# A change to a kernel

A Trainium2 kernel in Tile. Each change is traced through the code before it is run; then its result is given, and at the end why.

## The inputs

From the reference program:

~~~python
D_MODEL = 1024
BATCH = 1
SEQ = 1024
DEPTH = 1
GDN_HEADS = 4
GDN_HEAD_DIM = 128
GDN_WIDTH = GDN_HEADS * GDN_HEAD_DIM
GDN_CONV = 4
GDN_CHUNK = 64
NSA_Q_HEADS = 8
NSA_KV_HEADS = 2
NSA_HEAD_DIM = 64
NSA_WIDTH = NSA_Q_HEADS * NSA_HEAD_DIM
NSA_KV_WIDTH = NSA_KV_HEADS * NSA_HEAD_DIM
NSA_CMP_LEN = 32
NSA_CMP_STRIDE = 16
NSA_CMP_HIDDEN = 256
NSA_SEL_LEN = 64
NSA_TOPN = 16
NSA_WINDOW = 512
NSA_QBLOCK = 64
NSA_FORCE_SCORE = 1e4
NEG_INF = -1e30
MIX_WIDTH = GDN_WIDTH + NSA_WIDTH
IN_SIZES = (GDN_WIDTH, GDN_WIDTH, GDN_WIDTH, GDN_WIDTH, GDN_HEADS, GDN_HEADS,
            NSA_WIDTH, NSA_KV_WIDTH, NSA_KV_WIDTH, NSA_KV_WIDTH, NSA_KV_WIDTH,
            NSA_KV_WIDTH, NSA_KV_WIDTH, 3 * NSA_Q_HEADS)
IN_WIDTH = 4 * GDN_WIDTH + 2 * GDN_HEADS + NSA_WIDTH + 6 * NSA_KV_WIDTH + 3 * NSA_Q_HEADS
D_FF = 2816
LN_EPS = 1e-5
RMS_EPS = 1e-6
L2_EPS = 1e-6
DN_ALPHA = (2 * DEPTH) ** 0.25
DN_BETA = (8 * DEPTH) ** -0.25
~~~

The reference program's inputs, by name, type and shape:

~~~text
x: float32 [1, 1024, 1024]
ln1_g: float32 [1, 1024]
ln1_b: float32 [1, 1024]
ffn1_wg: float32 [1, 1024, 2816]
ffn1_wu: float32 [1, 1024, 2816]
ffn1_wd: float32 [1, 2816, 1024]
w_in: float32 [1, 1024, 3360]
gdn_conv_w: float32 [1, 4, 1536]
gdn_a_log: float32 [1, 4]
gdn_dt_bias: float32 [1, 4]
gdn_norm_w: float32 [1, 128]
nsa_cmp_pos_k: float32 [1, 32, 64]
nsa_cmp_pos_v: float32 [1, 32, 64]
nsa_cmp_k_w1: float32 [1, 2048, 256]
nsa_cmp_k_w2: float32 [1, 256, 64]
nsa_cmp_v_w1: float32 [1, 2048, 256]
nsa_cmp_v_w2: float32 [1, 256, 64]
w_out: float32 [1, 1024, 1024]
ln2_g: float32 [1, 1024]
ln2_b: float32 [1, 1024]
ffn2_wg: float32 [1, 1024, 2816]
ffn2_wu: float32 [1, 1024, 2816]
ffn2_wd: float32 [1, 2816, 1024]
ln3_g: float32 [1, 1024]
ln3_b: float32 [1, 1024]
~~~

## The kernel

This version passes the check below. Parts that the changes do not touch are left out, as marked.

~~~python
import itertools
import math
from contextlib import ExitStack
import concourse.bass as bass
import concourse.tile as tile
from concourse import mybir
from concourse._compat import with_exitstack
F32 = mybir.dt.float32
F32R = mybir.dt.float32r
BF16 = mybir.dt.bfloat16
U8 = mybir.dt.uint8
AF = mybir.ActivationFunctionType
ALU = mybir.AluOpType
AX = mybir.AxisListType
PSUM = bass.MemoryType.PSUM
P = 128
T = 1024
NT = T // P
D = 1024
ND = D // P
FF = 2816
NF = FF // P
ALPHA = 2.0 ** 0.25
LN_EPS = 1e-5
GH = 4
HQ = 8
DH = 64
NC = (T - 32) // 16 + 1
C_Z, C_B, C_NQ, C_KC, C_VC, C_KS, C_VS, C_KW, C_VW = 1536, 2048, 2056, 2568, 2696, 2824, 2952, 3080, 3208
IN_W = 3360
NEG = -1e30
class Ring:
    def __init__(self, *rooms):
        self.rooms = itertools.cycle(rooms)
    def tile(self, shape, dtype, name, **kw):
        pool, tag = next(self.rooms)
        return pool.tile(shape, dtype, name=name, tag=tag, **kw)
class Layer:
    def __init__(self, ctx, tc, dbg=()):
        self.ctx, self.tc, self.nc, self.dbg = ctx, tc, tc.nc, dbg
        self.dram = ctx.enter_context(tc.tile_pool(name="dram", bufs=1, space=bass.MemoryType.DRAM, reuse_waits="tile"))
        self.consts()
        self.big = ctx.enter_context(tc.tile_pool(name="big", bufs=1, reuse_waits="tile"))
    def consts(self):
        nc = self.nc
        c = self.ctx.enter_context(self.tc.tile_pool(name="const", bufs=1, reuse_waits="tile"))
        self.cpool = c
        warm = c.tile([P, 8], F32, name="mhalf", padded_shape=[P, 32])
        self.m_below = c.tile([P, P], BF16, name="m_below")
        self.ident = c.tile([P, P], F32, name="ident")
        nc.gpsimd.memset(self.ident, 0.0)
        nc.gpsimd.affine_select(self.ident, self.ident, pattern=[[-1, P]], compare_op=ALU.not_equal,
                                fill=1.0, base=0, channel_multiplier=1)
        def ramp(name, dtype, inside, fill, cmp, cm, step, t=None):
            t = c.tile([P, P], dtype, name=name) if t is None else t
            nc.gpsimd.memset(t, inside)
            nc.gpsimd.affine_select(t, t, pattern=[[step, P]], compare_op=cmp, fill=fill, base=0,
                                    channel_multiplier=cm)
            return t
        nc.gpsimd.memset(warm, 0.0)
        nc.scalar.activation(warm[:, 0:1], warm[:, 1:2], AF.Silu)
        with self.tc.tile_pool(name="wps", bufs=1, space=PSUM, reuse_waits="tile") as wps:
            pt = wps.tile([P, P], F32, name="warm")
            for _ in range(16):
                nc.tensor.transpose(pt, self.ident, self.ident)
        self.identb = c.tile([P, P], BF16, name="identb")
        nc.vector.tensor_copy(self.identb, self.ident)
        ramp("m_below", BF16, 0.0, NEG, ALU.is_ge, -1, 1, self.m_below)
        self.m_above = ramp("m_above", BF16, 0.0, NEG, ALU.is_ge, 1, -1)
        self.m_upto = ramp("m_upto", BF16, 0.0, NEG, ALU.is_gt, -1, 1)
        self.ut = ramp("ut", F32, 1.0, 0.0, ALU.is_ge, -1, 1)
        self.sl = ramp("sl", F32, 1.0, 0.0, ALU.is_gt, 1, -1)
        self.mhalf = warm
        nc.gpsimd.memset(self.mhalf, -0.5)
    def scratch(self, name, shape, dtype=F32):
        if name in self.dbg:
            return self.dbg[name]
        return self.dram.tile(shape, dtype, name=name)
    def split(self, hi, lo, src, hi_eng="act", lo_eng=None):
        nc = self.nc
        if hi_eng == "act":
            nc.scalar.copy(hi, src)
        else:
            nc.vector.tensor_copy(hi, src)
        (lo_eng or nc.vector).tensor_tensor(lo, src, hi, op=ALU.subtract)
    def rsqrt(self, out, src, scale, eps):
        nc = self.nc
        nc.vector.tensor_scalar(out, src, scale, eps, op0=ALU.mult, op1=ALU.add)
        n = out.shape[1]
        nc.gpsimd.tensor_tensor(out, out, self.mhalf[:, :n], op=ALU.pow)
    def alloc_xT(self):
        self.xh, self.xl = [[self.xp[2 * i + u].tile([P, ND, 512], F32R, name=n) for u in range(2)] for i, n in enumerate(("xh", "xl"))]
    def transpose_half(self, ps, half, finish):
        nc = self.nc
        for kc in range(ND):
            pt = ps.tile([P, 4, P], F32, name="tp")
            for j in range(4):
                nc.tensor.transpose(pt[:, j, :], self.acc[half * 4 + j][:, kc * P:(kc + 1) * P], self.ident)
            finish(kc, slice(half * 512, half * 512 + 512), pt.rearrange("p a b -> p (a b)"))
    def acc_tile(self, t, shape=None, dtype=F32):
        return self.big.tile(shape or [P, D], dtype, name="acc", tag=f"acc{t}")
    def parts_of(self, src, hi, lo, scale=None):
        nc = self.nc
        def job(raw, prep):
            nc.sync.dma_start(raw, src)
            for d, t in zip((hi, lo), prep(raw, scale)):
                nc.sync.dma_start(d, t.rearrange("p k f -> p (k f)").bitcast(F32))
        return job
    def columns(self, raw, vecs):
# ... lines 110 to 114 left out
        c = self.cpool.tile([P, n], F32, name="cols", padded_shape=[P, -(-n // 8) * 8])
        self.cols = [c[:, i * ND:(i + 1) * ND] for i in range(4)]
        self.cw, self.nw = c[:, 4 * ND:n - 1], c[:, n - 1:n]
        def finish(pp):
            nc.tensor.transpose(pp[:, :n], raw[:n], self.ident[:n, :n])
            nc.vector.tensor_copy(c, pp[:, :n])
        return finish
    def weights(self, w, col):
        nc = self.nc
        raw = self.raws.tile([P, ND, P], F32, "wraw")
        nc.sync.dma_start(raw, w[:, col:col + P].rearrange("(k p) f -> p k f", p=P))
        wh = self.his.tile([P, ND, P], F32R, "wh")
        wl = self.los.tile([P, ND, P], F32R, "wl")
        self.split(wh, wl, raw)
        return wh, wl
    def product(self, pool, name, wh, wl, halves=range(2), ps=None):
        nc, xh, xl = self.nc, self.xh, self.xl
        ps = ps or [pool.tile([P, 512], F32, name=name) for _ in range(2)]
        for half in halves:
            for kc in range(ND):
                for i, (ws, xs) in enumerate(((wh, xh), (wh, xl), (wl, xh))):
                    nc.tensor.matmul(ps[half], ws[:, kc, :], xs[half][:, kc, :], start=(kc == 0 and i == 0),
                                     stop=(kc == ND - 1 and i == 2))
        return ps
    def hidden(self, wg, wu, hd, cols, halves, rows, extra, jobs):
        nc, tc = self.nc, self.tc
        eng = mybir.EngineType
        h0, h1 = halves
        with ExitStack() as st:
            def pool(n, **kw):
                return st.enter_context(tc.tile_pool(name=n, reuse_waits="tile", **kw))
# ... lines 146 to 158 left out
            X = {}
            tt = nc.vector.tensor_tensor
            def ev(k=None, shape=[P, 512], dtype=F32):
                k = next(late["ev"]) if k is None else min(k, len(ep) - 1)
                return ep[k].tile(shape, dtype, name="ev")
            def bank(k=None):
                k = next(late["bk"]) if k is None else min(k, len(bp) - 1)
                return bp[k].tile([P, 512], F32, name="bk")
            def chunk(kh, kc, th):
                pt = bank()
                for j in range(4):
                    nc.tensor.transpose(pt[:, j * P:(j + 1) * P],
                                        self.acc[th * 4 + j][:, (4 * kh + kc) * P:(4 * kh + kc + 1) * P], self.ident)
                return pt
            def take(kh, kc, pt, out):
                if cols is None:
                    nc.scalar.copy(out, pt)
                else:
                    g, b = cols
                    nc.scalar.activation(out, pt, AF.Identity, bias=b[:, 4 * kh + kc:4 * kh + kc + 1],
                                         scale=g[:, 4 * kh + kc:4 * kh + kc + 1])
                return out
            def put(n, kc, src):
                h, l = X[n, 0][kc], X[n, 1][kc]
                nc.scalar.copy(h, src)
                tt(l, src, h.bitcast(F32), op=ALU.subtract)
            for n in ("t2", "t1", "x22", "x11", "x21"):
                for u in range(2):
                    t = xp[n].tile([P, 4, 512], F32R, name=f"{n}{u}")
                    X[n, u] = [t[:, kc, :] for kc in range(4)]
            def load(w, p, parts=1):
                raw = wring.tile([P, ND, 2 * P], F32, "wraw")
                src = w[:, 2 * p * P:2 * (p + 1) * P].rearrange("(k p) f -> p k f", p=P)
                n = ND // parts
                def part(i):
                    nc.sync.dma_start(raw[:, i * n:(i + 1) * n], src[:, i * n:(i + 1) * n])
                if parts == 1:
                    part(0)
                    return raw
                return raw, part
            def aside():
                t = wring.tile([P, 4, 512], F32, "xf")
                return [t[:, kc, :] for kc in range(4)]
            class Unit:
                def __init__(u, raw):
                    q = lambda i, j: raw[:, 4 * j:4 * j + 4, i * P:(i + 1) * P]
                    u.w11, u.w12, u.w21, u.w22 = q(0, 0), q(0, 1), q(1, 0), q(1, 1)
                    u.s, u.p, u.g, u.w = {}, {}, {}, {}
                    u.adder = nc.gpsimd
                def sum(u, n, a, b, o, e=None):
                    if n in u.s:
                        return
                    t = sp.tile([P, 4, P], F32, name="st")
                    (e or u.adder).tensor_tensor(t, a, b, op=o)
                    u.s[n] = t
                def prep(u, src, early=False, scale=None):
                    h, l = [ev(0, [P, 4, P], F32R) if early else op.tile([P, 4, P], F32R, name=n) for n in ("wh", "wl")]
                    if scale is None:
                        nc.scalar.copy(h, src)
                        nc.vector.tensor_tensor(l, src, h.bitcast(F32), op=ALU.subtract)
                    else:
                        nc.scalar.mul(h, src, scale)
                        nc.vector.scalar_tensor_tensor(l, src, scale, h.bitcast(F32), op0=ALU.mult, op1=ALU.subtract)
                    return h, l
                def mul(u, src, x):
                    return u.run(u.w.pop(x) if x in u.w else u.prep(src), x)
                def run(u, hl, x, k=None):
                    h, l = hl
                    ps = bank(k)
                    for kc in range(4):
                        for i, (w, v) in enumerate(((h, X[x, 0]), (h, X[x, 1]), (l, X[x, 0]))):
                            nc.tensor.matmul(ps, w[:, kc, :], v[kc], start=(kc == 0 and i == 0),
                                             stop=(kc == 3 and i == 2))
                    return ps
                def do(u, n):
                    add, sub = ALU.add, ALU.subtract
                    if n == 1:
                        u.sum(1, u.w21, u.w22, add)
# ... lines 237 to 276 left out
            class Gate(Unit):
                def done(u, i, j, t):
                    nc.scalar.activation(t, t, AF.Silu)
                    u.g[i, j] = t
            class Up(Unit):
                def done(u, i, j, t):
                    (nc.vector if u.f + 2 == NF else nc.gpsimd).tensor_tensor(t, t, u.gate.g[i, j], op=ALU.mult)
                    u.g[i, j] = t
                    if (i, j) != (0, 1):
                        u.store({(0, 0): 0, (1, 0): 1, (1, 1): 2}[i, j], t)
                def store(u, n, t):
                    (nc.gpsimd if u.f + 2 == NF else nc.sync).dma_start(hd[u.f // 2][n], t)
                def quarters(u):
                    a11, a12, a21, a22 = (u.g[i, j] for j in range(2) for i in range(2))
                    s1, s2, s4 = ev(), ev(), ev()
                    tt(s1, a21, a22, op=ALU.add)
                    u.store(3, s1)
                    tt(s2, s1, a11, op=ALU.subtract)
                    u.store(4, s2)
                    tt(s4, a12, s2, op=ALU.subtract)
                    u.store(6, s4)
                    tt(a21, a11, a21, op=ALU.subtract)
                    u.store(5, a21)
            rows(h0, 0)
# ... lines 301 to 312 left out
            v.gate, v.f = g, 0
            add, sub = ALU.add, ALU.subtract
            f11, f12 = [], aside()
            engines = {eng.DVE, eng.Activation, eng.Pool}
            if cols is None:
                engines.add(eng.PE)
            with tc.manual_schedule(engines=engines):
                def room(n, th):
                    for i in range(2):
                        ts = [self.acc_tile(self.slot[4 * th + 2 * i + k], [P, 2, 512], F32R) for k in range(2)]
                        X[n, i] = [ts[kc // 2][:, kc % 2, :] for kc in range(4)]
                c11 = []
                with tc.high_priority():
                    for kc in range(4):
                        pt = chunk(0, kc, h0)
                        f11.append(ev())
                        if cols is not None:
                            take(0, kc, pt, f11[kc])
                        put("x11", kc, pt if cols is None else f11[kc])
                        c11.append(pt)
                    if cols is not None:
                        nc.scalar.activation(self.cpool.tile([P, 1], F32, name="nmr", bufs=3), f11[3][:, 0:1], AF.Silu)
                        w1 = [u.prep(u.w11, True) for u in both]
                        for kc in range(4):
                            put("x21", kc, take(1, kc, chunk(1, kc, h0), f12[kc]))
                if cols is None:
                    w1 = [u.prep(u.w11) for u in both]
                    for kc in range(4):
                        take(0, kc, c11[kc], f11[kc])
                def sums(e=None):
                    for u in both:
                        u.sum(1, u.w21, u.w22, add, e)
                    for u in both:
                        u.sum(2, u.s[1], u.w11, sub, e)
                    for u in both:
                        u.sum(4, u.w12, u.s[2], sub, e)
                    for u in both:
                        u.sum(3, u.w11, u.w21, sub, e)
# ... lines 351 to 358 left out
                def firsts():
                    for u in both:
                        u.a = ev(1)
                        nc.scalar.copy(u.a, u.p[1])
# ... lines 363 to 366 left out
                T = []
                for kc in range(4):
# ... lines 369 to 371 left out
                    T.append(ev())
                    tt(T[kc], pt if cols is None else f12[kc], f11[kc], op=sub)
                    if cols is None:
                        take(0, kc, pt, f12[kc])
# ... lines 376 to 394 left out
                def ready(n, src, vals, between=None):
                    w = [g.prep(src(g))]
                    for kc in range(4):
                        put(n, kc, vals[kc])
                    if between is not None:
                        between()
                    return w + [v.prep(src(v))]
                def go(i, n, w, k=None):
                    for u, x in zip(both, w):
                        u.p[i] = u.run(x, n, k)
                def t3(kc):
                    tt(f12[kc], c22[kc], f12[kc], op=sub)
# ... lines 407 to 463 left out
    def ffn(self, wg, wu, wd, cols, halves, rows, extra, resid, name, tail=None, jobs=()):
        nc, tc = self.nc, self.tc
        NQ = NF // 2
        hd = self.scratch(name, [NQ, 7, P, 512])
        self.hidden(wg, wu, hd, cols, halves, rows, extra, list(jobs))
        with ExitStack() as st:
            def pool(n, **kw):
                return st.enter_context(tc.tile_pool(name=n, reuse_waits="tile", **kw))
# ... lines 472 to 486 left out
            for p in (10, 9, 8, 0, 1, 2, 3, 4, 5, 6, 7):
                pad = 0 if p < 10 else 512 if tail is not None else 2560
                tsum[p] = (tp if p > 7 else tq).tile([P, 512], F32, name="T", tag=f"T{p}", padded_shape=[P, 512 + pad])
            self.stats = sp.tile([P, NT, 2, 6], F32, name="dst")
            def raw(src):
                t = rring.tile([P, 512], F32, "raw")
                nc.sync.dma_start(t, src)
                return t
            def b(p, i, j):
                return raw(wd[(2 * p + i) * P:(2 * p + i + 1) * P, j * 512:j * 512 + 512])
            def right(n, p):
                if n == 1:
                    b11, b12 = b(p, 0, 0), b(p, 0, 1)
                    tt(tsum[p], b12, b11, op=ALU.subtract)
                    return b11
                if n == 6:
                    tt(tsum[p], b(p, 1, 1), tsum[p], op=ALU.subtract)
                    return tsum[p]
                if n == 5:
                    b22 = b(p, 1, 1)
                    tt(b22, b22, tsum[p], op=ALU.subtract)
                    return b22
                if n == 3:
                    b22 = b(p, 1, 1)
                    t3[p] = lp.tile([P, 512], F32, name="t3", tag=f"t3{p}")
                    tt(t3[p], b22, b(p, 0, 1), op=ALU.subtract)
                    return b22
                if n == 2:
                    b21 = b(p, 1, 0)
                    tt(tsum[p], tsum[p], b21, op=ALU.subtract)
                    return b21
                return t3[p] if n == 7 else tsum[p]
            slots = iter("EFBACDGH" + "ABCDGEFH" * 9)
            def operands(n, p):
                r = next(slots)
                ah, al, bh, bl = [where[r].tile([P, 512], F32R, name=k, tag=r + k) for k in ("ah", "al", "bh", "bl")]
                self.split(ah, al, raw(hd[p][{1: 0, 2: 1, 4: 2, 5: 3, 6: 4, 7: 5, 3: 6}[n]]))
                self.split(bh, bl, right(n, p))
                return ah, al, bh, bl
            def mul(ps, ops, t, start, stop):
                ah, al, bh, bl = ops
                for i, (a, w) in enumerate(((ah, bh), (ah, bl), (al, bh))):
                    nc.tensor.matmul(ps, a[:, t * P:(t + 1) * P], w, start=start and i == 0, stop=stop and i == 2)
            def banks():
                pd = next(pds)
                return [pd.tile([P, 512], F32, name="dn") for t in range(4)]
            def add(t, u, ps, k=c):
                cs = slice(u * 512, u * 512 + 512)
                nc.vector.scalar_tensor_tensor(acc[t][:, cs], ps, k, acc[t][:, cs], op0=ALU.mult, op1=ALU.add)
            def half_stats(t, u):
                nc.vector.bn_stats(self.stats[:, t, u, :], acc[t][:, u * 512:u * 512 + 512])
            def rows_of(j):
                return range(4 * halves[j], 4 * halves[j] + 4)
            def fetch(j, u, first):
                def each(p):
                    if p in range(first, first + 8, 2):
                        t = rows_of(j)[(p - first) // 2]
                        if t not in acc:
                            acc[t] = self.acc_tile(t)
                        ready(t, slice(u * 512, u * 512 + 512))
                return each
            def product(n, between=None):
                ps = banks()
                for p in range(NQ):
                    ops = operands(n, p)
                    for t in range(4):
                        mul(ps[t], ops, t, p == 0, p == NQ - 1)
                    if between is not None:
                        between(p)
                return ps
            def plus(t, u, src):
                cs = slice(u * 512, u * 512 + 512)
                tt(acc[t][:, cs], acc[t][:, cs], src, op=ALU.add)
            lo, hi = rows_of(0), rows_of(1)
            both = [lp.tile([P, 2, 512], F32, name="U", tag="y", bufs=4) for _ in range(2)]
            U = [both[t // 2][:, t % 2, :] for t in range(4)]
# ... lines 563 to 596 left out
            def last():
                for t in range(4):
                    for p in range(NQ - late, NQ):
                        mul(ps[t], ops[p], t, False, p == NQ - 1)
                    add(hi[t], 0, ps[t], -c)
                    half_stats(hi[t], 0)
                    done(hi[t])
            if tail is None:
                last()
            else:
                eng = mybir.EngineType
                with tc.manual_schedule(engines={eng.DVE, eng.Activation, eng.Pool}):
                    last()
    def ln_stats(self, src, st=None, eps=LN_EPS):
        nc, c = self.nc, self.cpool
        if st is None:
            st = c.tile([P, 2, 6], F32, name="bnst", bufs=2)
            for j in range(2):
                nc.vector.bn_stats(st[:, j, :], src[:, j * 512:(j + 1) * 512])
        mv = c.tile([P, 2], F32, name="mv", bufs=3)
        nc.vector.bn_aggr(mv, st)
        rstd = c.tile([P, 1], F32, name="rstd", bufs=3)
        self.rsqrt(rstd, mv[:, 1:2], 1.0, eps)
        return mv, rstd
    def bcast(self, sb, vec, name, scale=None, q=None):
        nc = self.nc
        t = sb.tile([P, D], F32, name=name, bufs=1)
        (q or nc.sync).dma_start(t, vec.partition_broadcast(P))
        if scale is not None:
            nc.scalar.mul(t, t, scale)
        return t
    def ln_rows(self, a, st=None, eps=LN_EPS):
        nc = self.nc
        mv, rstd = self.ln_stats(a, st, eps)
        nmr = self.cpool.tile([P, 1], F32, name="nmr", bufs=3)
        nc.vector.scalar_tensor_tensor(nmr, mv[:, 0:1], -1.0, rstd, op0=ALU.mult, op1=ALU.mult)
        def finish(out=a):
            nc.gpsimd.tensor_scalar(out, a, rstd, nmr, op0=ALU.mult, op1=ALU.add)
            return out
        return finish
    def ln_feed(self, half, ps, sb, g, b):
        nc = self.nc
        def finish(kc, cs, pt):
            xt = sb.tile([P, 512], F32, name="xt", tag="silu")
            nc.scalar.activation(xt, pt, AF.Identity, bias=b[:, kc:kc + 1], scale=g[:, kc:kc + 1])
            self.split(self.xh[half][:, kc, :], self.xl[half][:, kc, :], xt, "act" if kc % 2 else "dve")
        self.transpose_half(ps, half, finish)
# ... lines 644 to 651 left out
        def scale(t):
            a = self.acc[t]
            nc.vector.scalar_tensor_tensor(a, a, ALPHA, ga, op0=ALU.mult, op1=ALU.mult)
            nc.vector.scalar_tensor_tensor(a, ba, ALPHA, a, op0=ALU.mult, op1=ALU.add)
            nc.gpsimd.dma_start(self.x1[t * P:(t + 1) * P, :], a)
        return scale
    def ln_out(self, g, b, out, sb, eps):
        nc = self.nc
        gb, bb = self.bcast(sb, g, "gb", q=nc.gpsimd), self.bcast(sb, b, "bb", q=nc.gpsimd)
        def each(t):
            a = self.acc[t]
            y = sb.tile([P, D], F32, name="y", bufs=4)
            mv, rstd = self.ln_stats(a, self.stats[:, t], eps)
            nc.vector.scalar_tensor_tensor(y, a, mv[:, 0:1], gb, op0=ALU.subtract, op1=ALU.mult)
            for u in range(2):
                cs = slice(u * 512, u * 512 + 512)
                nc.vector.scalar_tensor_tensor(y[:, cs], y[:, cs], rstd, bb[:, cs], op0=ALU.mult, op1=ALU.add)
                nc.sync.dma_start(out[t * P:(t + 1) * P, cs], y[:, cs])
        return each
    def rows_to_cols(self, sb, ps, src, n, name):
        nc = self.nc
        raw = sb.tile([n, P], F32, name="r2c", padded_shape=[P, P])
        nc.sync.dma_start(raw, src)
        pp = ps.tile([P, 512], F32, name="pr")
        nc.tensor.transpose(pp[:, :n], raw, self.ident[:n, :n])
        t = sb.tile([P, n], F32, name=name, bufs=1, padded_shape=[P, -(-n // 32) * 32])
        nc.vector.tensor_copy(t, pp[:, :n])
        return t
    def conv_block(self, b, pp=None):
        nc, ps, sb, cw = self.nc, self.ps, self.sb, self.cw
        pp = pp or self.product(ps, "pr", *self.weights(self.w_in, b * P))
        xp = sb.tile([P, T + 3], F32, name="xp", padded_shape=[P, T + 64])
# ... lines 684 to 686 left out
        c = sb.tile([P, T], F32, name="cv", bufs=3)
        nc.vector.tensor_scalar(c, xp[:, 0:T], cw[:, b:b + 1], None, op0=ALU.mult)
        for j in range(1, 4):
            nc.vector.scalar_tensor_tensor(c, xp[:, j:j + T], cw[:, j * 12 + b:j * 12 + b + 1], c,
                                           op0=ALU.mult, op1=ALU.add)
        nc.scalar.activation(c, c, AF.Silu)
        nc.sync.dma_start(self.qkvT[b], c)
    def q_block(self, b):
        nc, ps, sb, w_in = self.nc, self.ps, self.sb, self.w_in
        pp = self.product(ps, "pr", *self.weights(w_in, C_NQ + b * P))
        qh = sb.tile([P, T], F32R, name="kh", tag="cv", bufs=3)
        ql = sb.tile([P, T], F32R, name="kl", tag="cv", bufs=3)
        for h in range(2):
            nc.scalar.mul(qh[:, h * 512:(h + 1) * 512], pp[h], DH ** -0.5)
            nc.vector.scalar_tensor_tensor(ql[:, h * 512:(h + 1) * 512], pp[h], DH ** -0.5, qh[:, h * 512:(h + 1) * 512].bitcast(F32),
                                           op0=ALU.mult, op1=ALU.subtract)
        for h in range(2):
            for u, q in enumerate((qh, ql)):
                nc.sync.dma_start(self.qd[2 * b + h, u * DH:(u + 1) * DH, :], q[h * DH:(h + 1) * DH, :].bitcast(F32))
    def k_block(self, br, col):
        nc, ps, sb, w_in = self.nc, self.ps, self.sb, self.w_in
        pp = self.product(ps, "pr", *self.weights(w_in, col))
        kh = sb.tile([P, T], F32R, name="kh", tag="cv", bufs=3)
        kl = sb.tile([P, T], F32R, name="kl", tag="cv", bufs=3)
        for h in range(2):
            self.split(kh[:, h * 512:(h + 1) * 512], kl[:, h * 512:(h + 1) * 512], pp[h])
        for i, kk in enumerate((kh, kl)):
            nc.sync.dma_start(self.kd[br, i], kk.bitcast(F32))
    def c_block(self, i, col):
        nc, ps, sb, w_in = self.nc, self.ps, self.sb, self.w_in
        pp = self.product(ps, "pr", *self.weights(w_in, col))
        kv = sb.tile([P, T], F32, name="kv", tag="cv", bufs=3)
        for h in range(2):
            nc.scalar.copy(kv[:, h * 512:(h + 1) * 512], pp[h])
        nc.sync.dma_start(self.cd[i], kv)
    def cmp_mlp(self, i, pos, w1, w2, is_v):
        nc, ps, sb, w_in = self.nc, self.ps, self.sb, self.w_in
        KC, VC = self.KC, self.VC
        B = sb.tile([P, 2, T + 16], F32, name="cB", bufs=1)
        src = self.cd[i].rearrange("(h d) t -> d h t", h=2)
# ... lines 727 to 731 left out
        w2s = sb.tile([P, 2, 2, DH], F32, name="w2s")
# ... lines 733 to 735 left out
        hid = sb.tile([P, 2, 2, DH], F32, name="hid")
        ph = [ps.tile([P, 512], F32, name="pr")[:, :P] for _ in range(2)]
        for j in range(16):
            if j % 4 == 0:
                w = self.raws.tile([P, 4, 256], F32, "w1")
                nc.sync.dma_start(w, w1[j * P:(j + 4) * P, :].rearrange("(j p) f -> p j f", p=P))
            xj = sb.tile([P, 2, DH], F32, name="xj", bufs=3)
# ... lines 743 to 747 left out
        for c in range(2):
            x = sb.tile([P, P], F32, name="gx", tag="r2c")
            nc.vector.tensor_copy(x, ph[c])
            u = sb.tile([P, P], F32, name="gu")
# ... lines 752 to 757 left out
        def finish():
            if not is_v:
                pk = ps.tile([P, 512], F32, name="pr")[:, :P]
# ... lines 761 to 764 left out
            else:
                nc.vector.memset(hid[:, :, :, NC:], 0.0)
                for head in range(2):
                    pv = ps.tile([P, 512], F32, name="pr")[:DH, :P]
# ... lines 769 to 772 left out
    def nat_block(self):
# ... lines 774 to 778 left out
        rest = sb.tile([P, 2, 2, n], F32R, name="nwr", tag="cB", padded_shape=[P, 2, 2, 520], bufs=1)
        room = [[parts[2 * u][:], parts[2 * u + 1][:], rest[:, u]] for u in range(2)]
        for dst, col, w in ((0, C_VS, P), (P, C_VW, P), (256, C_VW + P, 24), (280, C_B, 8)):
            cs = slice(dst, dst + w)
            raw = self.raws.tile([P, ND, P], F32, "nraw")
            nc.sync.dma_start(raw[:, :, :w], w_in[:, col:col + w].rearrange("(k p) f -> p k f", p=P))
            for i, ks in enumerate((slice(0, 3), slice(3, 6), slice(6, 8))):
                self.split(room[0][i][:, :, cs], room[1][i][:, :, cs], raw[:, ks, :w])
        for t in range(NT):
            ts = slice(t % 4 * P, t % 4 * P + P)
            xh, xl = self.xh[t // 4], self.xl[t // 4]
            pp = ps.tile([P, 512], F32, name="pr")
# ... lines 791 to 799 left out
    def project(self, ln_g, ln_b, w_in, a_log, dt_bias, pos_k, pos_v, k_w1, k_w2, v_w1, v_w2, outer):
# ... lines 801 to 808 left out
        self.gts = self.mid.tile([P, NT, 32], F32, name="gts")
        self.KC = self.mid.tile([P, 2, 2, DH], F32R, name="KC")
        self.VC = self.mid.tile([DH, 2, 2, DH], F32R, name="VC")
        with ExitStack() as st:
            p1, p2 = [st.enter_context(tc.tile_pool(name=f"pw{i}", bufs=1, reuse_waits="tile")) for i in range(2)]
            self.raws, self.his, self.los = Ring((p1, "r0"), (p1, "r1"), (p2, "r2")), Ring((p1, "h0"), (p2, "h1")), Ring((p1, "l0"), (p2, "l1"))
            self.sb = st.enter_context(tc.tile_pool(name="psb", bufs=1, reuse_waits="tile"))
            with ExitStack() as ps:
                self.ps = ps.enter_context(tc.tile_pool(name="pps", bufs=4, space=PSUM, reuse_waits="tile"))
                self.pg = ps.enter_context(tc.tile_pool(name="gps", bufs=4, space=PSUM, reuse_waits="tile"))
                ws = [self.weights(w_in, 4 * P)]
                with tc.tile_pool(name="ln", bufs=4, reuse_waits="tile") as lsb:
# ... lines 821 to 830 left out
                with tc.tile_pool(name="gc", bufs=1, reuse_waits="tile") as c1, tc.tile_pool(name="gb", bufs=2, reuse_waits="tile") as gb:
# ... lines 832 to 849 left out
    def attend(self):
        nc, tc = self.nc, self.tc
        eng = mybir.EngineType
        zd = self.scratch("zd", [T, D])
        acc = self.acc = {}
        with ExitStack() as st:
            def pool(n, **kw):
                return st.enter_context(tc.tile_pool(name=n, reuse_waits="tile", **kw))
# ... lines 858 to 868 left out
            def load_w(u):
                for i, x in enumerate((self.xh, self.xl)):
                    x[u] = self.xp[2 * i + u].tile([P, ND, 512], F32R, name=("xh", "xl")[i])
                for k in (4, 6, 0, 2):
                    for i, x in enumerate((self.xh, self.xl)):
                        loads.append(lambda i=i, x=x[u], k=k: nc.sync.dma_start(
                            x[:, k:k + 2, :].bitcast(F32), self.wo[i, u, k:k + 2].rearrange("k p c -> p k c")))
            def z_blocks():
                def load(n, k):
                    w = op.tile([P, 2, 4, P], F32R, name="zw", tag=("oh", "ol")[k], bufs=1)
                    nc.sync.dma_start(w.bitcast(F32), self.zw[n % 4][:, k].rearrange("p i (k f) -> p i k f", f=P))
                    return w
                w = [load(0, k) for k in range(2)]
                for n in range(8):
                    u, b = divmod(n, 4)
                    pp = self.zps.tile([P, 512], F32, name="pr")
                    for kc in range(ND):
# ... lines 886 to 892 left out
                        if n == 0 and kc in (3, 5):
                            for br in range(2):
                                self.nsa_keys(1, br, kc // 5, nk.tile([P, 2, 512], F32R, name=f"ks{br}{kc // 5}"))
                    z = zp.tile([P, 512], F32, name="z", padded_shape=[P, T])
# ... lines 897 to 902 left out
            def tile_out(t):
                o = oT.pop(t)
                zT = op.tile([P, GH, P], F32, name="zT", bufs=1)
                for d, src in ((o[:, 0:GH, :], self.od), (zT, self.zT)):
                    nc.sync.dma_start(d, src[:, :, t * P:(t + 1) * P].rearrange("c p t -> p c t"))
                z = zp.tile([P, D], F32, name="z")
# ... lines 909 to 913 left out
                oh, ol = [op.tile([P, ND, P], F32R, name=k, tag=k if t else "o", bufs=1 if t else 3) for k in ("oh", "ol")]
# ... lines 915 to 918 left out
                for u in range(2):
                    cs = slice(u * 512, u * 512 + 512)
                    pp = self.zps.tile([P, 512], F32, name="pr")
                    while loads:
                        loads.pop(0)()
                    ks = list(range(GH, ND)) + list(range(GH))
                    for kc in ks:
                        for i, (a, w) in enumerate(((oh, self.xh), (oh, self.xl), (ol, self.xh))):
                            nc.tensor.matmul(pp, a[:, kc, :], w[u][:, kc, :], start=(kc == ks[0] and i == 0),
                                             stop=(kc == ks[-1] and i == 2))
                        yield
                        if add is not None:
                            add()
                            add = None
                    def add(pp=pp, cs=cs):
                        nc.vector.tensor_tensor(z[:, cs], pp, z[:, cs], op=ALU.add)
                yield
                add()
                yield
                fin[t] = self.ln_rows(z)
            filler = []
            def fill():
                if loads:
                    loads.pop(0)()
                while filler:
                    try:
                        next(filler[0])
                        return True
                    except StopIteration:
                        filler.pop(0)
                return False
# ... lines 950 to 988 left out
            def units_of(t, kv, o):
                out = []
                for n, unit, chain, scale, parts in self.nsa_tile(t, kv, o):
                    def done(chain=chain, scale=scale, parts=parts):
                        chain()
                        self.todo.append((self.clock, scale))
                        backs.append((self.clock + 7, parts))
                    for k in range(n):
                        out.append((unit.need(k), lambda k=k, unit=unit: unit(k), done if k == n - 1 else None))
                return out
            slot_of = self.slot = {7: 7, 6: 6, 5: 3, 4: 2, 3: 5, 2: 4, 1: 1, 0: 0}
            with tc.manual_schedule(engines={eng.PE}):
                groups = [(t, kv) for t in reversed(range(NT)) for kv in range(2)]
                def group(g):
                    t, kv = groups[g]
                    if kv == 0:
                        oT[t] = op.tile([P, ND, P], F32, name="o", bufs=3)
                    return units_of(t, kv, oT[t])
# ... lines 1007 to 1039 left out
    def first(self, x, wg, wu, wd, vecs, w_in, w_out):
# ... lines 1041 to 1047 left out
        self.slot = {t: t for t in range(NT)}
        self.acc = {t: self.acc_tile(t) for t in range(NT)}
        def rows(th, kh):
            cs = slice(kh * 512, kh * 512 + 512)
            for t in range(4 * th, 4 * th + 4):
                nc.sync.dma_start(self.acc[t][:, cs], x[t * P:(t + 1) * P, cs])
        def resid(sb):
            return lambda t, cs: nc.sync.dma_start(self.acc[t][:, cs], x[t * P:(t + 1) * P, cs])
        self.ffn(wg, wu, wd, None, (0, 1), rows, lambda raw: self.columns(raw, vecs), resid, "h1", jobs=jobs)
    def second(self, wg, wu, wd, g, b, tail):
        nc = self.nc
        zs = self.scratch("zs", [T, D])
        def keep():
            for t in range(NT):
                nc.gpsimd.dma_start(zs[t * P:(t + 1) * P, :], self.acc[t])
        def resid(sb):
            ga, ba = self.bcast(sb, g, "ga", q=nc.gpsimd), self.bcast(sb, b, "ba", q=nc.gpsimd)
            def ready(t, cs):
                a = self.acc[t][:, cs]
                nc.sync.dma_start(a, zs[t * P:(t + 1) * P, cs])
                nc.vector.tensor_tensor(a, a, ga[:, cs], op=ALU.mult)
                nc.vector.tensor_tensor(a, a, ba[:, cs], op=ALU.add)
            return ready
        self.ffn(wg, wu, wd, self.cols[2:4], (1, 0), lambda th, kh: None, keep, resid, "h2", tail)
    def bank(self):
        return self.pg.tile([P, GH, P], F32, name="ga", tag="tp")
    @staticmethod
    def col(t):
        return t.unsqueeze(2).broadcast_to([P, GH, P])
    @staticmethod
    def row(t):
        return t.unsqueeze(1).broadcast_to([P, GH, P])
    def gdn_couple(self, a_log, dt_bias):
# ... lines 1081 to 1086 left out
        with tc.tile_pool(name="ga", bufs=2, reuse_waits="tile") as sb:
            al = sb.tile([P, GH], F32, name="al")
            nc.sync.dma_start(al, a_log.partition_broadcast(P))
            dt = sb.tile([P, GH], F32, name="dt")
            nc.sync.dma_start(dt, dt_bias.partition_broadcast(P))
            nc.scalar.activation(al, al, AF.Exp)
            def small(name, pool=sb):
                return pool.tile([P, NT, GH], F32, name=name, bufs=1)
            def rep(t):
                return t.unsqueeze(1).broadcast_to([P, NT, GH])
# ... lines 1097 to 1116 left out
            E = self.E = c1.tile([P, 3, NT, GH], F32, name="E")
            ones = sb.tile([P, P], F32, name="ones", bufs=1)
# ... lines 1119 to 1124 left out
            r = self.sb.tile([P, NT, 2, GH], F32, name="r")
            def front(n):
                ts = slice(n * P, (n + 1) * P)
                kq = sb.tile([P, 2, GH, P], F32, name="kq", bufs=4)
# ... lines 1129 to 1131 left out
                for i in range(2):
# ... lines 1133 to 1135 left out
                    if i == 0:
                        kn = sb.tile([P, GH, P], F32, name="kn", tag="tf", bufs=3)
                        nc.vector.tensor_copy(kn, pn)
                        nc.sync.dma_start(Kd[n], kn)
                    sq = sb.tile([P, GH, P], F32, name="sq", tag="tf", bufs=3)
# ... lines 1141 to 1143 left out
                nc.vector.tensor_scalar(rn, rn, 1e-6, None, op0=ALU.add)
                nc.gpsimd.tensor_tensor(rn, rn, self.mhalf[:, :8], op=ALU.pow)
                br = sb.tile([P, GH], F32, name="br")
                nc.vector.tensor_tensor(br, r[:, n, 0, :], beta[:, n, :], op=ALU.mult)
                lb = sb.tile([P, GH, P], F32, name="lb", bufs=3)
                nc.vector.tensor_tensor(lb, row(self.sl), col(br), op=ALU.mult)
                return n, kq, lb
            def back(n, kq, lb):
                def tmp(name):
                    return sb.tile([P, GH, P], F32, name=name, tag="tmp", bufs=3)
# ... lines 1154 to 1167 left out
                M = sb.tile([P, GH, P], F32, name="M", bufs=1)
                QK = sb.tile([P, GH, P], F32, name="QK", bufs=1)
# ... lines 1170 to 1179 left out
            z = sb.tile([P, GH, P], F32, name="z0", tag="tmp", bufs=3)
# ... lines 1181 to 1190 left out
            Mb = sb.tile([P, 32, 32], F32, name="Mb", tag="kq", bufs=4)
            Yb = sb.tile([P, 32, 32], F32, name="Yb", tag="kq", bufs=4)
# ... lines 1193 to 1198 left out
            for k in range(31):
                t = sb.tile([P, 256], F32, name="yt")
                n, m = k + 1, 31 - k
                t = t[:, :n * m].rearrange("p (a b) -> p a b", a=n)
                nc.vector.tensor_tensor(t, Yb[:, 0:n, k:k + 1].broadcast_to([P, n, m]),
                                        Mb[:, k:k + 1, n:].broadcast_to([P, n, m]), op=ALU.mult)
                nc.vector.tensor_tensor(Yb[:, 0:n, n:], Yb[:, 0:n, n:], t, op=ALU.subtract)
            for k in range(4):
                bs = slice(32 * k, 32 * k + 32)
# ... lines 1208 to 1214 left out
    def gdn_run(self, c1, sb):
# ... lines 1216 to 1220 left out
        for b in (32, 64):
            m = sb.tile([P, GH, P], F32, name="mask", tag="tmp", bufs=2)[:, 0, :]
# ... lines 1223 to 1229 left out
            mX[b] = c1.tile([P, P], U8, name=f"mx{b}")
# ... lines 1231 to 1233 left out
            mY[b] = c1.tile([P, P], U8, name=f"my{b}")
            nc.vector.tensor_copy(mY[b], pt[:, 0, :])
        def prepare(n):
            ts = slice(n * P, (n + 1) * P)
            def load(name, bufs):
                return sb.tile([P, GH, P], F32, name=name, bufs=bufs)
# ... lines 1240 to 1243 left out
            M, QK, Y = load("M2", 1), load("QK2", 2), load("Y", 2)
# ... lines 1245 to 1250 left out
            X = sb.tile([P, GH, P], F32, name="X", bufs=1)
            nc.scalar.copy(X, px)
            for b in (32, 64):
# ... lines 1254 to 1256 left out
                W = sb.tile([P, GH, P], F32, name="W", bufs=1)
# ... lines 1258 to 1267 left out
            kbe = sb.tile([P, GH, P], F32, name="kbe", tag="X", bufs=1)
            for h in range(GH):
                nc.scalar.mul(kbe[:, h, :], kn[:, h, :], bre[:, n, h:h + 1])
            kt = sb.tile([P, GH, P], F32, name="kt")
# ... lines 1272 to 1276 left out
            bv = sb.tile([P, GH, P], F32, name="bv", bufs=1)
# ... lines 1278 to 1281 left out
            wT = sb.tile([P, GH, P], F32, name="wT")
            nc.scalar.mul(wT, pw, -1.0)
            return qT, kt, bv, QK, Y, wT
        S = c1.tile([P, GH, P], F32, name="S")
        def step(n, qT, kt, bv, QK, Y, wT):
            ts = slice(n * P, (n + 1) * P)
            def tmp(name):
                return sb.tile([P, GH, P], F32, name=name, tag="tmp", bufs=2)
# ... lines 1290 to 1294 left out
            vn = sb.tile([P, GH, P], F32, name="vn", bufs=1)
# ... lines 1296 to 1315 left out
            o = sb.tile([P, GH, P], F32, name="o", bufs=2)
# ... lines 1317 to 1320 left out
            m = sb.tile([P, GH], F32, name="m")
# ... lines 1322 to 1329 left out
            def store():
                pt = bank()
                for h in range(GH):
                    nc.tensor.transpose(pt[:, h, :], o[:, h, :], self.ident)
                oT = tmp("oT")
                nc.vector.tensor_copy(oT, pt)
                nc.sync.dma_start(self.od[:, :, ts].rearrange("c p t -> p c t"), oT)
# ... lines 1337 to 1346 left out
    def nsa_consts(self):
        nc, gts, c1 = self.nc, self.gts, self.mid
        mcmp = self.mcmp = c1.tile([P, NT, DH], BF16, name="mcmp")
# ... lines 1350 to 1352 left out
        some = c1.tile([P, NT, HQ], F32, name="some")
        nc.gpsimd.memset(some, 1.0)
        nc.gpsimd.affine_select(some, some, pattern=[[P, NT], [0, HQ]], compare_op=ALU.is_ge, fill=0.0,
                                base=-31, channel_multiplier=1)
        gate = self.gate = c1.tile([P, NT, HQ, 3], F32, name="gate")
# ... lines 1358 to 1362 left out
    def nsa_keys(self, kv, br, half, tile):
        hd = slice(kv * DH, (kv + 1) * DH)
        src = self.kd[br, :, hd, half * 512:half * 512 + 512].rearrange("u d t -> d u t")
        for dst in range(2):
            self.nc.sync.dma_start(tile[dst * DH:(dst + 1) * DH].bitcast(F32), src)
        self.KS[kv, br, half] = tile
    def nsa_tile(self, i, kv, o):
        nc, tc = self.nc, self.tc
        KS, V, KC, VC, mcmp, gate = self.KS, self.V, self.KC, self.VC, self.mcmp, self.gate
        G = HQ // 2
        sb, pp, psc, pst = self.nsb, self.npp, self.nps, self.npt
        qs = self.nqs.tile([P, G, P], F32R, name="qs")
# ... lines 1375 to 1377 left out
        def gather(pr, c, keys, v, first, last, free):
            th, tl = [], []
            def turn():
                pt = pst.tile([P, G, P], F32, name="pt")
                for h in range(G):
                    nc.tensor.transpose(pt[:keys, h, :], pr()[:, h, c:c + keys], self.ident)
                th.append(sb.tile([P, 512], F32R, name="th", bufs=3))
                tl.append(sb.tile([P, 512], F32R, name="tl", bufs=3))
                flat = pt[:keys].rearrange("p a b -> p (a b)")
                nc.scalar.copy(th[0][:keys], flat)
                if free:
                    self.live -= 1
                return lambda: nc.vector.tensor_tensor(tl[0][:keys], flat, th[0][:keys], op=ALU.subtract)
            def add():
                if first:
                    po.append(self.npo.tile([P, 512], F32, name="po"))
                for w in (th[0], tl[0]):
                    nc.tensor.matmul(po[0], v, w[:keys], start=(first and w is th[0]), stop=(last and w is tl[0]))
                if last:
                    self.soon.append(finish)
            return turn, add
        def gate_of(br):
            return gate[:, i, kv * G:(kv + 1) * G, br]
        def row(t, n):
            return t.unsqueeze(2).broadcast_to([P, G, n])
        def compressed():
            live = {}
            def unit(k):
                ps = psc.tile([P, 512], F32, name="sc")[:, :G * DH].rearrange("p (h n) -> p h n", h=G)
# ... lines 1407 to 1412 left out
                nm = self.nc1.tile([P, G], F32, name="cnm", bufs=2)
                nc.vector.tensor_reduce(nm, ps, axis=AX.X, op=ALU.max, negate=True)
                pr = live["pr"] = pp.tile([P, G, DH], F32, name="pc", bufs=2)
# ... lines 1416 to 1418 left out
            def scale():
                pr = live["pr"]
                sm = self.nc1.tile([P, G], F32, name="csm", bufs=2)
                nc.vector.tensor_reduce(sm, pr, axis=AX.X, op=ALU.add)
                nc.vector.reciprocal(sm, sm)
                nc.vector.tensor_tensor(sm, sm, gate_of(0), op=ALU.mult)
                nc.vector.tensor_tensor(pr, pr, row(sm, DH), op=ALU.mult)
            return 1, unit, lambda: None, scale, [gather(lambda: live["pr"], 0, DH,
                                                         VC[:, kv].rearrange("p a d -> p (a d)"), True, False, False)]
        def keyed(br, k0, masks, last):
# ... lines 1429 to 1432 left out
            def unit(k):
                j, h = divmod(k, G)
                if k == 0:
                    live["nm"] = self.nc1.tile([P, n, G], F32, name="nm", padded_shape=[P, 2, G], bufs=4)
                    live["sm"] = self.nc1.tile([P, n, G], F32, name="sm", padded_shape=[P, 2, G], bufs=4)
                t0, t1 = cuts[j], cuts[j + 1]
                w = (t1 - t0) * P
                if h == 0:
                    self.live += 1
                    prs[j] = self.prs.tile([P, G, w], F32, "pr", padded_shape=[P, G, 512])
# ... lines 1443 to 1445 left out
                ps = psc.tile([P, 512], F32, name="sc")
# ... lines 1447 to 1455 left out
            def chain():
                live["f"] = self.nc1.tile([P, n, G], F32, name="f", padded_shape=[P, 2, G], bufs=4)
                if n == 2:
                    nm, f = live["nm"], live["f"]
                    lo = live["lo"] = self.nc1.tile([P, G], F32, name="lo", padded_shape=[P, 32], bufs=4)
                    nc.vector.tensor_tensor(lo, nm[:, 0], nm[:, 1], op=ALU.min)
                    nc.vector.tensor_tensor(nm, lo.unsqueeze(1).broadcast_to([P, 2, G]), nm, op=ALU.subtract)
                    nc.scalar.activation(f, nm, AF.Exp)
            def scale():
# ... lines 1465 to 1486 left out
        def finish():
            ov = sb.tile([P, 2, 2, P], F32, name="ov")
            nc.scalar.copy(ov.rearrange("p a b c -> p (a b c)"), po[0])
            sw = sb.tile([P, 2, P], F32, name="sw", bufs=1)
            nc.sync.dma_start(sw[0:DH], ov[DH:P, :, 0, :])
            nc.sync.dma_start(sw[DH:P], ov[0:DH, :, 1, :])
            self.todo.append((self.clock + 4, lambda: swap(ov, sw)))
        def swap(ov, sw):
            for u in range(2):
                rows = slice(u * DH, (u + 1) * DH)
                nc.gpsimd.tensor_tensor(o[rows, 4 + 2 * kv:6 + 2 * kv, :], ov[rows, :, u, :], sw[rows], op=ALU.add)
# ... lines 1498 to 1501 left out
def tile_hybrid_layer(ctx, tc, x, ln1_g, ln1_b, ffn1_wg, ffn1_wu, ffn1_wd, w_in, gdn_conv_w, gdn_a_log,
# ... lines 1503 to 1510 left out
    with ExitStack() as st:
        k.xp = [st.enter_context(tc.tile_pool(name=f"xT{i}", bufs=1, reuse_waits="tile")) for i in range(4)]
        k.mid = st.enter_context(tc.tile_pool(name="mid", bufs=1, reuse_waits="tile"))
# ... lines 1514 to 1520 left out
_INS = ['x', 'ln1_g', 'ln1_b', 'ffn1_wg', 'ffn1_wu', 'ffn1_wd', 'w_in', 'gdn_conv_w', 'gdn_a_log',
# ... lines 1522 to 1524 left out
_OUTS = [((1, 1024, 1024), 'float32')]
def kernel(**inputs):
    import numpy as _np
    import concourse.bacc as _bacc
    import concourse.tile as _tile
    from concourse import mybir as _mybir
    from concourse.bass_utils import run_bass_kernel_spmd as _run
    nc = _bacc.Bacc("TRN2", target_bir_lowering=False, num_devices=1)
    arrays, args = {}, []
    for name in _INS:
        a = _np.ascontiguousarray(inputs[name])
        arrays[f"in_{name}_dram"] = a
        args.append(nc.dram_tensor(f"in_{name}_dram", a.shape, _mybir.dt.from_np(a.dtype), kind="ExternalInput").ap())
    for i, (shape, dtype) in enumerate(_OUTS):
        dt = _mybir.dt.from_np(_np.dtype(dtype))
        args.append(nc.dram_tensor(f"out_{i}_dram", shape, dt, kind="ExternalOutput").ap())
# ... lines 1541 to 1546 left out
~~~

## The check

Each version is built for the chip and then run in the instruction-level simulator with its race detector on. The run must end, and the outputs must be finite and agree with the reference within bounds. A version can fail by a data race, a semaphore race, a deadlock, NaN or inf, wrong values, a read of memory that it has not written, or a refusal by the build. The simulator fills memory that was never written with NaN and refuses most reads of bytes that still belong to an earlier tile. Tile gives a tile its slot at its first write; tiles of one tag take their slots in the order in which the code first writes them, while other ready work may be reordered; a deadlock over slots is found when the kernel is built. The race detector takes semaphore waits and drains, with what follows from them, as order. Queue order serves between TensorE's matmuls and transposes, except in the row-tile case below; on another engine it does not order a compute instruction's write after an earlier compute instruction's read, whatever the distance. It also counts as data races, when nothing orders them, two engines on one PSUM bank and 32-partition quadrant, reads included; two matmuls from different row tiles of one tiling mode into one bank and quadrant; and two Pool instructions in which different Q7 cores both read or both write the same 16 partitions, the cores being counted from each operand's start partition. A wait on an engine's compute instruction covers its earlier compute instructions. Most reads of SBUF or PSUM bytes last written under another tensor's name are refused, padding included.

## Change 1, to the kernel above

~~~diff
--- before.py
+++ after.py
@@ -215,7 +215,7 @@
                     h, l = [ev(0, [P, 4, P], F32R) if early else op.tile([P, 4, P], F32R, name=n) for n in ("wh", "wl")]
                     if scale is None:
                         nc.scalar.copy(h, src)
-                        nc.vector.tensor_tensor(l, src, h.bitcast(F32), op=ALU.subtract)
+                        u.low = nc.vector.tensor_tensor(l, src, h.bitcast(F32), op=ALU.subtract)
                     else:
                         nc.scalar.mul(h, src, scale)
                         nc.vector.scalar_tensor_tensor(l, src, scale, h.bitcast(F32), op0=ALU.mult, op1=ALU.subtract)
@@ -333,6 +333,8 @@
                     if cols is not None:
                         nc.scalar.activation(self.cpool.tile([P, 1], F32, name="nmr", bufs=3), f11[3][:, 0:1], AF.Silu)
                         w1 = [u.prep(u.w11, True) for u in both]
+                        tc.add_manual_dep(self.newest.ins, v.low.ins.name, mybir.DependencyInfo(
+                            mybir.DependencyClass.NoSync, mybir.DependencyReason.DATA), reason="order")
                         for kc in range(4):
                             put("x21", kc, take(1, kc, chunk(1, kc, h0), f12[kc]))
                 if cols is None:
@@ -931,7 +933,7 @@
                             add()
                             add = None
                     def add(pp=pp, cs=cs):
-                        nc.vector.tensor_tensor(z[:, cs], pp, z[:, cs], op=ALU.add)
+                        self.newest = nc.vector.tensor_tensor(z[:, cs], pp, z[:, cs], op=ALU.add)
                 yield
                 add()
                 yield
~~~

### Trace

1. The diff, hunk by hunk.
- Hunk 1, `prep`: the unscaled VectorE subtract that writes `l` keeps its operands, and its handle is stored as `u.low`.
- Hunk 2, `hidden`, branch `cols is not None`: one NoSync edge is added between `self.newest.ins` and `v.low.ins.name`, inside `manual_schedule(engines={DVE, Activation, Pool})` and `high_priority()`.
- Hunk 3, `tile_out`: the VectorE add of `pp` (pool `zps`, name "pr") into `z[:, cs]` keeps its operands, and its handle is stored as `self.newest`.
- No tile, shape, bank, tag or index changes.

2. Do the new names exist when hunk 2 is traced? `first` calls `self.ffn(wg, wu, wd, None, ...)`, so the branch is skipped there. `second` passes `self.cols[2:4]`, so the branch is traced once. `second` stores `self.acc[t]` with `keep` and transposes it in `chunk`, which places it after `attend`. The call order in `tile_hybrid_layer` is left out. By then `add` has run 16 times (8 tiles, two values of `u`), so `self.newest` is set.
`w1 = [u.prep(u.w11, True) for u in both]` passes no scale, so the branch that sets `u.low` runs for each unit. `v` is used as a member of `both` in `zip(both, w)` with `w = [g.prep(...)] + [v.prep(...)]`, so `v.low` is set one line before the call.

3. Which instruction is `self.newest`? `groups` runs `t` from 7 down to 0. For each tile, `u = 0` defines `add` with columns 0:512, called during the first `kc` of `u = 1`. The `add` for `u = 1`, columns 512:1024, is called after the loop. The last traced is therefore the add of columns 512:1024 of the last tile out, presumably tile 0. The driver lines 950 to 988 and 1007 to 1039 are left out. Call it A.

4. Which instruction is `v.low`? `prep` with `early` takes `h, l` from `ev(0, [P, 4, P], F32R)`. The subtract reads `u.w11`, a view of a `wraw` tile, and `h`. It is the second of the two subtracts in `w1`. Call it B. Both A and B are on VectorE, A traced long before B.

5. Which way does the edge point? The call has the form `add_manual_dep(from_inst, to_inst.name, ...)`, with A as `from_inst` and B as `to_inst`. The companion call `issue_after(ins)` is described as adding an edge to `ins` from each instruction its block traces on `ins`'s engine, which then queues behind `ins`. In those terms the "from" instruction waits and the "to" instruction goes first. The argument types agree: the instruction object receives the dependency and the name is what it depends on. So A, traced earlier, is made to follow B.

6. Does B already follow A? The chain is run through the printed lines.
- A writes `z[:, 512:1024]`. `fin[t] = self.ln_rows(z)` reads both halves with `bn_stats`, and its `finish` writes the normalised rows on GpSimd.
- `second` uses `halves = (1, 0)`, so `h0 = 1` and `chunk(0, kc, h0)` transposes `self.acc[4..7]`. The data of `f11[0..3]` and `x11` comes from tiles 4 to 7, not from tile 0. By data alone, B depends only on the weight load and the ScalarE copy of `h`.
- `hidden` opens its own pools, among them `ep` and `wring`, after `attend` has closed `op`, `zp` and `zps`. Where they land is decided in lines 146 to 158, which are left out. Any tile on B's path that reuses the bytes of tile 0's `z`, or the bank of its last `pp`, must wait for A under `reuse_waits="tile"`.
- The manual schedule holds VectorE in written order: the four `put("x11", ...)` subtracts, the subtract for `g`, then B. ScalarE runs `take` and `put` copies before `h`. B thus inherits the waits of `chunk`'s four `bank()` tiles, four `ev()` tiles, `X["x11"]` and the `wraw` ring.

7. Does that close a cycle? If one of those tiles overlaps what A reads or writes, B follows A and the new edge makes A follow B. Neither could be issued. The early rooms `ev(0)` and the high priority suggest that this opening was built to overlap the tail of `attend`, on rooms freed early, which would leave B free to go before A. In that case the edge only delays A: `chunk` first needs tile 0's rows in the `h1` chunks, written after `w1`.

8. Can the edge cause a race or wrong values? It adds order and removes no wait. A and B share no bytes by name, and Tile still emits the data waits for each. Values stay the same whichever goes first.

9. Weighing. A race, NaN, wrong values or a stale read cannot follow from an added order edge. The open risk is the backward edge of step 5, which deadlocks at build if B's predecessors need memory or order released by A. The printed lines show no such dependency: `halves = (1, 0)` keeps B's data path on tiles 4 to 7, and `ev(0)` gives it the early room. The riskiest point is that edge, and these two lines argue that B can precede A. The forecast is a pass, with a build-time deadlock the main alternative.

Verdict before the run: it passes the check (chance of passing: 62 in 100).

### Result

The version deadlocked.

~~~text
DeadlockException: Deadlock detected!
Tile wraw_15220 (needed by I-15221, InstDMACopy from kernel.py::194) is waiting for a slot of tag 'wraw' (without tag= or offset=, a tile's tag is its name) of pool 'fw0' (bufs=1); all of that tag's slots are held by wraw_14718.
Tile wraw_15222 (needed by I-15223, InstDMACopy from kernel.py::194) is waiting for a slot of tag 'wraw' (without tag= or offset=, a tile's tag is its name) of pool 'fw1' (bufs=1); all of that tag's slots are held by wraw_14719.
If the tiles on a line above must be live at the same time, raise bufs= for their tag or give some of them another tag.
  line 1543, in kernel: with _tile.TileContext(nc) as tc:
~~~

## Why change 1 failed

Another version passed the same check. Against the failing version:

~~~diff
--- before.py
+++ after.py
@@ -45,7 +45,7 @@
         nc = self.nc
         c = self.ctx.enter_context(self.tc.tile_pool(name="const", bufs=1, reuse_waits="tile"))
         self.cpool = c
-        warm = c.tile([P, 8], F32, name="mhalf", padded_shape=[P, 32])
+        warm = c.tile([P, 32], F32, name="mhalf")
         self.m_below = c.tile([P, P], BF16, name="m_below")
         self.ident = c.tile([P, P], F32, name="ident")
         nc.gpsimd.memset(self.ident, 0.0)
@@ -70,7 +70,7 @@
         self.m_upto = ramp("m_upto", BF16, 0.0, NEG, ALU.is_gt, -1, 1)
         self.ut = ramp("ut", F32, 1.0, 0.0, ALU.is_ge, -1, 1)
         self.sl = ramp("sl", F32, 1.0, 0.0, ALU.is_gt, 1, -1)
-        self.mhalf = warm
+        self.mhalf, self.sink = warm[:, 0:8], warm[:, 16:17]
         nc.gpsimd.memset(self.mhalf, -0.5)
     def scratch(self, name, shape, dtype=F32):
         if name in self.dbg:
@@ -331,7 +331,7 @@
                         put("x11", kc, pt if cols is None else f11[kc])
                         c11.append(pt)
                     if cols is not None:
-                        nc.scalar.activation(self.cpool.tile([P, 1], F32, name="nmr", bufs=3), f11[3][:, 0:1], AF.Silu)
+                        nc.scalar.activation(self.sink, f11[3][:, 0:1], AF.Silu)
                         w1 = [u.prep(u.w11, True) for u in both]
                         tc.add_manual_dep(self.newest.ins, v.low.ins.name, mybir.DependencyInfo(
                             mybir.DependencyClass.NoSync, mybir.DependencyReason.DATA), reason="order")
~~~

The manual edge closes a cycle through the tag "nmr". The deciding rule is the check's: tiles of one tag are first written in code order.

The edge makes `self.newest`, the last add into `z`, wait for `v.low`. That direction is inferred from the two results. After that add, `ln_rows(z)` writes an "nmr" tile from `mv` and `rstd`, which come from `z`. The Silu in `hidden` writes `self.cpool.tile([P, 1], F32, name="nmr", bufs=3)`, same pool and tag, so it follows that write. The manual schedule keeps the ScalarE copies into `h` behind the Silu, and `v.low` reads `h`. The cycle runs add, "nmr", Silu, `h`, `v.low`, add.

The message names only a consequence. wraw_14718 and wraw_14719 are likely the tiles that `prep` reads as `u.w11`, so they are never released. Raising `bufs` for 'wraw' would likely leave the cycle in place (not run).

The passing kernel has the same Silu line but no edge back, so the Silu only waited. The repair widens `warm` to 32 columns and sends the Silu to `self.sink = warm[:, 16:17]`, clear of `mhalf` in columns 0:8. This cuts the tag link and cures the fault.

On a chip. The build stops while the instructions are being ordered, so no program exists and nothing reaches a chip.

The trace in hindsight. Step 5 found the backward edge, and step 7 saw that it deadlocks if B must follow A. Step 7's condition was too narrow: it asked only for a tile that overlaps what A reads or writes, while the "nmr" tile is written downstream of A. Its suggestion that B was free to go before A, so that the edge only delays A, was wrong. Step 6 listed what B inherits and left one instruction out: "ScalarE runs `take` and `put` copies before `h`." The Silu stands directly above `w1 = [u.prep(u.w11, True) for u in both]`, on the same manually scheduled engine, and no step visited it.

For a tie back to A, step 6 tested only data flow and reuse of bytes or banks. It assumed no shared tag tied `hidden` to the tail of `attend`. The printed code shows one: `name="nmr", bufs=3` in `self.cpool` appears both in the Silu line and in `ln_rows`. Step 6 had already placed `ln_rows` after A, whichever tile comes last.

Step 9's "The printed lines show no such dependency" is therefore false. `halves = (1, 0)` and `ev(0)` close only the data path and the room for `h` and `l`. The trace named no second fault.

To carry over. When a manual edge makes an earlier-traced instruction wait for a later one, list everything ahead of the later one and of its producers on each manually scheduled engine, instructions whose output is never read included. Check each output's pool and tag against tiles first written downstream of the earlier instruction.
